# A change to a kernel

A Trainium2 kernel in raw Bass. Each change is traced through the code before it is run; then its result is given, and at the end why.

## The inputs

From the reference program:

~~~python
D_MODEL = 1024
BATCH = 1
SEQ = 256
DEPTH = 2
DEC_BATCH = 8
DEC_SEQ = 4
PAST_LEN = 1024
PAGE_SIZE = 128
HEAD_DIM = 64
A_HEADS = 6
A_BRANCHES = ((128, 1), (512, 4), (2048, 16))
A_MAX_WINDOW = 2048
B_HEADS = 10
B_KV_HEADS = 2
B_BLOCK = 256
B_TOPK = 3
Q_CHUNK = 128
C_WIDTH = 512
C_GROUP = 16
C_GROUPS = C_WIDTH // C_GROUP
C_STATE = 64
D_HEADS = 8
D_Q_LORA = 256
D_KV_LORA = 128
D_NOPE = 64
D_ROPE = 32
D_VDIM = 64
ROPE_THETA = 10000.0
P_HEADS = 8
P_NKEYS = 128
P_EXPERTS = P_NKEYS * P_NKEYS
P_DKEY = 256
P_TOPK = 16
P_CHUNK = 256
EPS = 1e-6
N_EVEN = (DEPTH + 1) // 2
N_ODD = DEPTH // 2
EVEN_IN = 3 * A_HEADS * HEAD_DIM + B_HEADS * HEAD_DIM + 2 * B_KV_HEADS * HEAD_DIM
EVEN_OUT = (A_HEADS + B_HEADS) * HEAD_DIM
ODD_IN = C_WIDTH + D_Q_LORA + D_KV_LORA + D_ROPE
ODD_OUT = C_WIDTH + D_HEADS * D_VDIM
kernel_name = 'hybrid_dilated_moba_s5_mla_peer_step'
F32 = jnp.float32
~~~

The reference program's inputs, by name, type and shape:

~~~text
x_prompt: float32 [1, 256, 1024]
x_sample: float32 [8, 4, 1024]
cache_a_k: float32 [1, 8, 1024, 6, 64]
cache_a_v: float32 [1, 8, 1024, 6, 64]
cache_b_k: float32 [1, 80, 128, 2, 64]
cache_b_v: float32 [1, 80, 128, 2, 64]
state_c_re: float32 [1, 8, 32, 64]
state_c_im: float32 [1, 8, 32, 64]
cache_d_ckv: float32 [1, 80, 128, 128]
cache_d_kpe: float32 [1, 80, 128, 32]
page_table: int32 [8, 8]
g_mix: float32 [2, 1024]
g_ffn: float32 [2, 1024]
ev_w_in: float32 [1, 1024, 2048]
ev_w_out: float32 [1, 1024, 1024]
ev_g_qa: float32 [1, 64]
ev_g_ka: float32 [1, 64]
ev_g_qb: float32 [1, 64]
ev_g_kb: float32 [1, 64]
od_w_in: float32 [1, 1024, 928]
od_w_out: float32 [1, 1024, 1024]
s5_a_re: float32 [1, 32, 64]
s5_a_im: float32 [1, 32, 64]
s5_log_dt: float32 [1, 32]
s5_b_re: float32 [1, 32, 64, 16]
s5_b_im: float32 [1, 32, 64, 16]
s5_c_re: float32 [1, 32, 16, 64]
s5_c_im: float32 [1, 32, 16, 64]
s5_d: float32 [1, 512]
s5_w_glu: float32 [1, 512, 512]
s5_b_glu: float32 [1, 512]
mla_g_cq: float32 [1, 256]
mla_g_ckv: float32 [1, 128]
mla_w_uq: float32 [1, 256, 768]
mla_w_uk: float32 [1, 128, 512]
mla_w_uv: float32 [1, 128, 512]
mla_g_qn: float32 [1, 64]
mla_g_qr: float32 [1, 32]
mla_g_kn: float32 [1, 64]
mla_g_kr: float32 [1, 32]
peer_w_q: float32 [2, 1024, 2048]
peer_k1: float32 [2, 8, 128, 128]
peer_k2: float32 [2, 8, 128, 128]
peer_u: float32 [2, 16384, 1024]
peer_v: float32 [2, 16384, 1024]
~~~

## The kernel

This version passes the check below. Parts that the changes do not touch are left out, as marked.

~~~python
import math
import numpy as np
import concourse.bass as bass
from concourse import mybir
from contextlib import ExitStack
F32 = mybir.dt.float32
F32R = mybir.dt.float32r
BF16 = mybir.dt.bfloat16
U32 = mybir.dt.uint32
I32 = mybir.dt.int32
ALU = mybir.AluOpType
ACT = mybir.ActivationFunctionType
AX = mybir.AxisListType.X
ds = bass.ds
P = 128
D = 1024
KC = D // P
SEQ, DEC_B, DEC_T = 256, 8, 4
NS = DEC_B * DEC_T
NT = SEQ + NS
TILES = ((0, P, 0), (1, P, P), (2, NS, SEQ))
PAST, PAGE = 1024, 128
PAGES = PAST // PAGE
HD = 64
AH, BH, BKV = 6, 10, 2
GQ = BH // BKV
NORMED = 2 * AH + BH + BKV
# ... lines 28 to 33 left out
DH, DN, DR = 8, 64, 32
DQK = DN + DR
CQ, CKV = 256, 128
SCH, SG2 = 16, 8
PH, TOPK, NK = 8, 16, 128
# ... lines 39 to 50 stand in the diff
    return max([n for n in range(e) if high_slot(n) == high_slot(e)], default=-1)
EPS = 1e-6
# ... lines 53 to 61 left out
class Carver:
    def __init__(self, regions, base, size):
        self.region, self.size, self.at = regions[base], size, 0
    def skip_to(self, at):
        self.at = at
        return self
    def take(self, *shape, parts=P, dt=F32):
        n = int(np.prod(shape)) // (2 if dt is BF16 else 1)
        assert self.at + n <= self.size, (self.at, n, self.size)
        v = self.region[0:parts, self.at:self.at + n]
        self.at += n
        if dt is not F32:
            v = v.bitcast(dt)
        if len(shape) == 2:
            v = v.rearrange("p (a b) -> p a b", b=shape[1])
        if len(shape) == 3:
            v = v.rearrange("p (a b c) -> p a b c", b=shape[1], c=shape[2])
        if len(shape) == 4:
            v = v.rearrange("p (a b c d) -> p a b c d", b=shape[1], c=shape[2], d=shape[3])
        return v
# ... lines 82 to 84 left out
def build(nc, I, O, stop=4):
    ctx = ExitStack()
    with ctx:
        sems = {}
        def sem(name):
            if name not in sems:
                sems[name] = ctx.enter_context(nc.semaphore(name))
            return sems[name]
        R1_0, R1_N = 6112, 19800
        R2_0, R2_N = R1_0 + R1_N, 19000
        RING_0, RING_N = R2_0 + R2_N, 8192
        base = (nc.sbuf_base + 31) // 32 * 32
        arena = {at: ctx.enter_context(nc.sbuf_tensor(name, [P, n], F32))
                 for name, at, n in (("keep", 0, R1_0), ("region1", R1_0, R1_N), ("region2", R2_0, R2_N), ("ring", RING_0, RING_N))}
        def tile_at(name, shape, at, dt=F32, parts=P):
            return nc.alloc_sbuf_tensor_at(name, [parts] + shape, dt, offset=base + 4 * at)[(slice(None),) * (1 + len(shape))]
        banks = [ctx.enter_context(nc.psum_tensor(f"bank{i}", [P, 512], F32)) for i in range(8)]
# ... lines 102 to 106 left out
        before = keep.take(NBLK, NBLK)
# ... lines 108 to 138 left out
        r3 = Carver(arena, RING_0, RING_N)
# ... lines 140 to 170 left out
        HID_AT, HT_AT = 5960, 3 * D
        HB = [HID_AT + k * ROWS * NT for k in range(5)]
# ... lines 173 to 213 left out
        class Row:
            def __init__(self, at, end):
                self.at, self.end = at, end
            def take(self, name, *shape, parts=P, dt=F32):
                v = tile_at(name, list(shape), self.at, dt, parts)
                self.at += (int(np.prod(shape)) + 7) // 8 * 8
                assert self.at <= self.end, (name, self.at, self.end)
# ... lines 221 to 227 stand in the diff
        Z2 = lat.take("z2", 3, CQ + CKV + DR)
        PT_SD = tile_at("mla_sample_probs_t", [PAGES + 1, P], lat.at)
# ... lines 230 to 252 stand in the diff
        ZG = tile_at("glu_in", [4, NT], BU0)
        SGM = tile_at("glu_gate", [4, NT], BU0 + 4 * NT)
        states.at += 4096
        STMP = states.take("s5_sample_tmp", 4, SCH, DEC_B)
        KPEN = states.take("kpe_new", NS, parts=DR)
        TBLDN = states.take("mask_new", 2, NS)
        RKN = states.take("key_scale_new", DH, DEC_T)
        RKNX = states.take("key_scale_new_x", NS)
        mid = Row(R2_0 + 3264, R2_0 + 15552)
        kt0 = mid.at
# ... lines 263 to 265 left out
        S_SD = tile_at("mla_sample_scores", [PAST + NS], kt0 + 4 * PAGES * P)
# ... lines 267 to 272 left out
        BU2 = late.at
        late.at += 2048
        Y = late.take("s5_out", 4, NT)
        OSD = late.take("mla_sample_out", P)
        CT = late.take("mla_sample_ct", DH, NS)
# ... lines 278 to 284 stand in the diff
        S0 = end.take("s5_state", 2, SCH, DEC_B)
        DSKIP = end.take("s5_skip", 4)
# ... lines 287 to 298 left out
        r3 = Carver(arena, RING_0, RING_N)
# ... lines 300 to 306 left out
        SIN = r3.take(3, DR // 2)
        W_UK = r3.take(512)
        W_UV = r3.take(512)
# ... lines 310 to 318 stand in the diff
        DB, AB = banks[0:4], banks[4:8]
        d_full, d_free, a_full, a_free = (sem(n) for n in ("dve_bank_full", "dve_bank_free", "act_bank_full", "act_bank_free"))
        block = ctx.enter_context(nc.Block())
        def live(n):
            return stop >= n
        def pages_of(queue, dst, src, b, name, first=0, count=PAGES):
            for j in range(count):
                at = b * PAGES + first + j
                page = queue.value_load(pages[0:1, at:at + 1], min_val=0, max_val=src.shape[0] - 1)
                queue.dma_start(dst[:, j, :], src[ds(page, 1), :, :].rearrange("a p n -> (a p) n")).then_inc(sem(name), 16)
        @block.sync
        def _(sp):
            nst = [0]
            def load(out, in_, name):
                sp.dma_start(out, in_).then_inc(sem(name), 16)
            def store(out, in_):
                sp.dma_start(out, in_).then_inc(sem("stored"), 16)
# ... lines 336 to 363 left out
            sp.wait_ge(sem("pages_loaded"), 16)
            pages_of(sp, KVS[1], I["pool_kv"], 1, "kvb_loaded1")
            sp.wait_ge(sem("prompt0_done"), 16)
# ... lines 367 to 369 left out
            sp.wait_ge(sem("q_spread"), 1)
            pages_of(sp, KVS[3], I["pool_kv"], 3, "kvb_loaded3")
            sp.wait_ge(sem("sample0_done"), 1)
# ... lines 373 to 375 left out
            for b in (5, 7):
                sp.wait_ge(sem("sample0_done"), b // 2)
                pages_of(sp, KVS[b % 4], I["pool_kv"], b, f"kvb_loaded{b % 4}")
            sp.wait_ge(sem("sample0_done"), 4)
# ... lines 380 to 382 left out
            def peer_loads(l):
                sp.wait_ge(sem("x_updated"), 2 * l + 1)
# ... lines 385 to 389 left out
                sp.wait_ge(sem("h_ready"), 6 * (2 * l + 2))
                for e in range(NK):
                    if e == 3:
                        sp.wait_ge(sem("peer_q_ready"), 16 * (l + 1))
                        sp.wait_ge(sem("h_split"), l + 1)
                    if e >= 4:
                        sp.wait_ge(sem("hidden_full"), l * NK + e - 3)
                    load(US[e % 4], I["peer_ut"][l, e], f"u_loaded{e % 4}")
                if l == 0 and live(3):
# ... lines 399 to 405 stand in the diff
                peer_loads(0)
            if live(3):
                sp.wait_ge(sem("x_updated"), 2)
# ... lines 409 to 424 left out
                sp.wait_ge(sem("h_ready"), 18)
                load(W_UQ, I["mla_w_uq"], "w_uq_loaded")
                sp.wait_ge(sem("latents_ready"), 3)
# ... lines 428 to 432 left out
                sp.wait_ge(sem("qct_ready"), 10)
# ... lines 434 to 448 stand in the diff
                sp.wait_ge(sem("quarter_ready"), 4)
# ... lines 450 to 454 left out
            if live(4):
                sp.wait_ge(sem("oc_ready"), 4)
                sp.wait_ge(sem("pages_used"), 4)
                load(W_QS[1][0], I["peer_w_q"][1, :, :, 0:512], "w_q_loaded0")
                peer_loads(1)
            for n, t in enumerate((2, 0, 1)):
                sp.wait_ge(sem("x_tile_updated"), 9 + n + 1)
# ... lines 462 to 465 left out
            sp.wait_ge(sem("stored"), nst[0])
        @block.gpsimd
        def _(pool):
# ... lines 469 to 494 left out
            if live(3):
                pool.wait_ge(sem("qct_ready"), 10)
                for b in (2, 3):
# ... lines 498 to 512 stand in the diff
                peer(1)
        @block.tensor
        def _(pe):
            nd, na = [0], [0]
            def to_dve():
                if nd[0] >= 4:
                    pe.wait_ge(d_free, nd[0] - 3)
                nd[0] += 1
                return DB[(nd[0] - 1) % 4]
            def to_act():
                if na[0] >= 4:
                    pe.wait_ge(a_free, na[0] - 3)
                na[0] += 1
                return AB[(na[0] - 1) % 4]
            def mm(out, pairs):
                for n, (lhsT, rhs) in enumerate(pairs):
                    ins = pe.matmul(out, lhsT, rhs, start=(n == 0), stop=(n == len(pairs) - 1))
                return ins
            def norm(k):
                for t, rows, _ in TILES:
                    pe.wait_ge(sem("h_tok_ready"), 3 * k + t + 1)
                    for c in range(2):
# ... lines 535 to 538 left out
                        ins.then_inc(d_full, 1)
            def prompt_attention(units, name, q_of, k_of, v_of, probs, pt):
                def scores(u):
# ... lines 542 to 547 left out
                    ins.then_inc(d_full, 1)
# ... lines 549 to 583 left out
            def out_projection(l, OT):
# ... lines 585 to 607 left out
                for c in range(KC):
                    for g in range(4):
                        ins = pe.matmul(bank[NS * g:NS * g + NS, 0:256], OT[:, c, SEQ:NT], columns(c, 256 * g, 256), start=(c == 0), stop=(c == KC - 1),
                                        skip_group_check=True)
# ... lines 612 to 614 left out
            def peer(l):
# ... lines 616 to 682 left out
                def pick(q):
# ... lines 684 to 690 left out
                    ins.then_inc(sem("picked_full"), 1)
                def values(q):
                    kind, j = GROUPS[q]
                    if q == NGR - 32:
                        pe.wait_ge(sem("x_tile_updated"), 6 * l + 4)
# ... lines 696 to 707 left out
                    else:
                        for h in range(2):
                            for i in range(4):
# ... lines 711 to 716 stand in the diff
                for k in (4, 6, 7):
                    clear(banks[k])
# ... lines 719 to 728 stand in the diff
                for c in range(2):
                    bank = to_dve()
                    for j in range(4):
                        ins = pe.transpose(bank[:, j * P:j * P + P], X[:, t, (4 * c + j) * P:(4 * c + j + 1) * P], ident)
                    ins.then_inc(d_full, 1)
            for t in range(2):
                pe.wait_ge(sem("h_ready"), 2 * (t + 1))
                for n in range(4):
                    pe.wait_ge(sem(f"w_in0_loaded{n}"), 16)
                    bank = to_act()
                    mm(bank[:, :], [(HT[:, c, t * P:t * P + P], W_IN0[:, c, 512 * n:512 * n + 512]) for c in range(KC)]).then_inc(a_full, 1)
                if t == 0:
                    pe.wait_ge(sem("h_tok_ready"), 3)
                    for c in range(2):
# ... lines 743 to 745 left out
                        ins.then_inc(d_full, 1)
            pe.wait_ge(sem("h_ready"), 6)
            bank = to_act()
            for c in range(KC):
                for g in range(4):
                    ins = pe.matmul(bank[NS * g:NS * g + NS, :], HT[:, c, SEQ:NT], W_IN0[:, c, 512 * g:512 * g + 512], start=(c == 0), stop=(c == KC - 1),
                                    skip_group_check=True)
            ins.then_inc(a_full, 1)
# ... lines 754 to 756 left out
            for t, rows, a in TILES:
                pe.wait_ge(sem("heads_normed"), t + 1)
                for c in range(NORMED // 4):
# ... lines 760 to 763 left out
                    ins.then_inc(a_full, 1)
# ... lines 765 to 852 left out
            def odd():
                pe.wait_ge(sem("x_tile_updated"), 6)
# ... lines 855 to 867 left out
                for c in range(KC):
                    for g in range(4):
                        ins = pe.matmul(bank[NS * g:NS * g + NS, 0:104], HT[:, c, SEQ:NT], W_IN1[:, c, 512 + 104 * g:616 + 104 * g], start=(c == 0), stop=(c == KC - 1),
                                        skip_group_check=True)
# ... lines 872 to 892 left out
                def states_in(g):
                    for s in range(4 * g, 4 * g + 4):
                        rows = slice(32 * (s % 4), 32 * (s % 4) + 32)
                        for k in range(2):
                            bank = to_act()
                            pe.matmul(bank[:, 0:SEQ], BT[rows, k, g, :], UT[rows, g, 0:SEQ], start=True, stop=True).then_inc(a_full, 1)
# ... lines 899 to 901 left out
                for g in range(4):
                    for k in range(2):
                        for q in range(4):
                            rows = slice(32 * q, 32 * q + 32)
                            ins = pe.matmul(four[q][:, (4 * k + g) * NS:(4 * k + g) * NS + NS], BT[rows, k, g, :], UT[rows, g, SEQ:NT], start=True, stop=True)
                            if g == 3 and k == 1:
                                ins.then_inc(a_full, 1)
                for t, rows, a in TILES:
                    pe.wait_ge(sem("qk_ready"), t + 1)
                    for src in (Q, KCAT):
                        if src is KCAT and t == 2:
                            continue
                        for c in range(2):
# ... lines 915 to 917 left out
                            ins.then_inc(a_full, 1)
# ... lines 919 to 927 left out
                bank = to_dve()
# ... lines 929 to 953 stand in the diff
                    for q in range(4):
                        rows = slice(32 * q, 32 * q + 32)
                        ins = mm(bank[rows, 0:SEQ], [(CBD[:, k, 4 * g + q, :], BU[g][:, k, q, :]) for k in range(2)])
                    ins.then_inc(d_full, 1)
                def sample_states_out():
                    pe.wait_ge(sem("samples_ready"), 1)
                    bank = to_dve()
                    for g in range(4):
                        for q in range(4):
                            rows = slice(32 * q, 32 * q + 32)
                            ins = mm(bank[rows, NS * g:NS * g + NS], [(CBD[:, k, 4 * g + q, :], BUS[:, k, 4 * g + q, :]) for k in range(2)])
                    ins.then_inc(d_full, 1)
# ... lines 966 to 971 stand in the diff
                            if r == 1:
                                pe.wait_ge(sem("kpp_loaded_by_pool1"), 16 * PAGES * 2)
                        for c in range(2):
# ... lines 975 to 980 left out
                            ins.then_inc(d_full, 1)
# ... lines 982 to 987 left out
                    ins.then_inc(d_full, 1)
                def latent_turn(r):
                    pe.wait_ge(sem("sd_exp"), r + 1)
                    for c0 in range(0, PAGES + 1, 4):
                        bank = to_act()
                        for c in range(c0, min(c0 + 4, PAGES + 1)):
                            w = P if c < PAGES else NS
                            ins = pe.transpose(bank[0:w, (c - c0) * P:(c - c0 + 1) * P], S_SD[:, c * P:c * P + w], ident)
                        ins.then_inc(a_full, 1)
                def latent_values(r):
                    pe.wait_ge(sem(f"values_loaded{r}"), 16 * 2 * PAGES)
                    pe.wait_ge(sem(f"values_loaded_by_pool{r}"), 16 * 2 * PAGES)
                    pe.wait_ge(sem("sd_pt"), 3 * (r + 1))
                    bank = to_dve()
                    for i in range(4):
                        rows = slice(32 * i, 32 * i + 32)
                        ins = mm(bank[rows, 0:P], [(PT_SD[:, k, rows], CKPV[4 * r + i][:, k, :]) for k in range(PAGES)]
                                 + [(PT_SD[0:NS, PAGES, rows], Z2[0:NS, 2, CQ:CQ + CKV])])
                        ins.then_inc(sem("pages_used"), 1)
                    pe.wait_ge(sem("pages_used"), 4 * (r + 1))
                    pe.nop().then_inc(d_full, 1)
                def latent_out_turn(r):
# ... lines 1010 to 1037 stand in the diff
                    ins = pe.matmul(bank[0:NS, h * HD:h * HD + HD], CT[:, h, :], W_UV[:, h * HD:h * HD + HD], start=True, stop=True)
                ins.then_inc(d_full, 1)
# ... lines 1040 to 1047 left out
        def _(act):
            nf, chain, done = [0], [0], {}
            def full():
                act.wait_ge(a_full, nf[0] + 1)
                nf[0] += 1
                return AB[(nf[0] - 1) % 4]
            def link(ins):
                chain[0] += 1
                ins.then_inc(sem("act_step"), 1)
                act.wait_ge(sem("act_step"), chain[0])
            def copy_out(out, src, name):
                link(act.copy(out, src))
                act.nop().then_inc(a_free, 1)
                act.nop().then_inc(sem(name), 1)
            def norm(k):
# ... lines 1063 to 1073 left out
                act.activation(rinv, rinv, ACT.Sqrt).then_inc(sem("norm_rinv"), 1)
# ... lines 1075 to 1077 left out
                    act.wait_ge(sem("x_tile_updated"), 6 * l + t + 1)
# ... lines 1079 to 1140 left out
            act.nop().then_inc(a_free, 1)
            act.nop().then_inc(sem("z_ready"), 4)
# ... lines 1143 to 1153 left out
            for n in range(len(SUNITS) + 1):
                if n >= 1:
                    chunks = AKC if SUNITS[n - 1][0] == "a" else PAGES
                    for c0 in range(0, chunks + 1, 4):
# ... lines 1158 to 1163 left out
                        act.nop().then_inc(a_free, 1)
                    act.nop().then_inc(sem("sample0_pt"), 1)
# ... lines 1166 to 1171 left out
            act.nop().then_inc(sem("ot_ready0"), 1)
# ... lines 1173 to 1175 left out
            act.activation(S5P[:, 3, :], S5P[:, 2, :], ACT.Exp).then_inc(sem("s5_mag"), 1)
            act.wait_ge(sem("s5_factors_made"), 1)
# ... lines 1178 to 1183 stand in the diff
                    copy_out(BT[:, k, :, :].rearrange("p a b -> p (a b)"), full()[:, :], "s5_bt_ready")
                act.wait_ge(sem("odd_small_loaded"), 16 * 16)
# ... lines 1186 to 1191 left out
                act.nop().then_inc(a_free, 1)
                act.nop().then_inc(sem("z2_ready"), 1)
                for m in range(4):
                    copy_out(UT[:, m, :], full()[:, 0:NT], "ut_ready")
                    if m < 3:
                        rows = TILES[m][1]
                        act.wait_ge(sem("latent_var"), m + 1)
                        act.activation(ST8I[0:rows, m, 0:3], ST8[0:rows, m, 0:3], ACT.Sqrt).then_inc(sem("latent_rinv"), 1)
# ... lines 1200 to 1203 left out
                def qk_root(t):
                    rows = TILES[t][1]
                    act.wait_ge(sem("qk_var"), t + 1)
                    act.activation(ST8I[0:rows, t, 0:24], ST8[0:rows, t, 0:24], ACT.Sqrt).then_inc(sem("qk_rinv"), 1)
# ... lines 1208 to 1226 left out
                units = [(p, qt) for p in range(4) for qt in range(2)]
                exps_prompt(units, "prompt1", S_D, P_D, SCALE_D)
# ... lines 1229 to 1245 stand in the diff
                def latent_turn(r):
                    for c0 in range(0, PAGES + 1, 4):
                        bank = full()
                        if c0 < PAGES:
                            link(act.copy(PT_SD[:, c0:c0 + 4, :].rearrange("p a b -> p (a b)"), bank[:, :]))
                        else:
# ... lines 1252 to 1280 stand in the diff
                act.nop().then_inc(a_free, 1)
                act.wait_ge(sem("oc_ready"), 4)
                act.nop().then_inc(sem("ot_ready1"), 1)
# ... lines 1284 to 1288 left out
        def _(dve):
            nf, chain = [0], [0]
            def full():
                dve.wait_ge(d_full, nf[0] + 1)
                nf[0] += 1
                return DB[(nf[0] - 1) % 4]
            def free():
                dve.nop().then_inc(d_free, 1)
            def step(ins):
                chain[0] += 1
                ins.then_inc(sem("dve_step"), 1)
            def settle():
                dve.wait_ge(sem("dve_step"), chain[0])
            def link(ins):
                step(ins)
                settle()
            def say(name, n=1):
                dve.nop().then_inc(sem(name), n)
            def TT(out, a, b, op):
                link(dve.tensor_tensor(out, a, b, op))
            def TS(out, a, s1, s2, op0, op1=None):
                link(dve.tensor_scalar(out, a, s1, s2, op0, op1) if op1 is not None else dve.tensor_scalar(out, a, s1, None, op0))
# ... lines 1311 to 1363 left out
                    say("x_tile_updated")
# ... lines 1365 to 1417 left out
            def s5_angles():
# ... lines 1419 to 1426 left out
                TS(par[5], par[5], PI_DOWN, -PI_DOWN, ALU.min, ALU.max)
                TS(par[6], par[5], -1.0, None, ALU.mult)
# ... lines 1429 to 1434 stand in the diff
                TT(par[12], par[7], par[9], ALU.mult)
                TS(par[13], par[11], -1.0, None, ALU.add)
# ... lines 1437 to 1443 left out
                TT(par[15], par[15], par[14], ALU.mult)
                TT(par[16], par[12], par[0], ALU.mult)
# ... lines 1446 to 1452 stand in the diff
            def s5_turns(hf, n):
                S, m = slice(SG2 * hf, SG2 * hf + SG2), 2 ** min(n, 6 + (n - 6) // 2)
# ... lines 1455 to 1471 left out
            def peer(l):
# ... lines 1473 to 1536 left out
                def one_hot(q):
                    n = l * NGR + q
                    dve.wait_ge(sem("i1_spread"), n + 1)
                    if n >= 2:
                        dve.wait_ge(sem("picked_full"), n - 1)
                    dve.tensor_scalar(OH1[:, q % 2].rearrange("p i k -> p (i k)"), banks[q % 2][:, :], pcol, None, ALU.is_equal).then_inc(sem("one_hot_ready"), 1)
                def weights(q):
                    n = l * NGR + q
                    toks = group_tokens(GROUPS[q])
                    dve.wait_ge(sem("picked_full"), n + 1)
# ... lines 1547 to 1554 left out
                def add_tile(t, last):
# ... lines 1556 to 1560 left out
                    else:
                        for h in range(2):
                            x = X[:, t, 512 * h:512 * h + 512]
                            TT(x, x, banks[6 - 2 * t + h][:, :], ALU.add)
                    say("x_tile_updated")
                lasts = {NS // 4 - 1: 2, NS // 4 + 31: 0, NS // 4 + 63: 1}
                for q in range(NGR + 2):
                    if q < NGR:
                        one_hot(q)
                    if 1 <= q <= NGR:
                        weights(q - 1)
                    if q - 2 in lasts:
                        add_tile(lasts[q - 2], q - 2)
                    if l == 0:
# ... lines 1575 to 1580 stand in the diff
                        if 0 <= n < 20:
# ... lines 1582 to 1587 stand in the diff
            dve.wait_ge(sem("gain_loaded"), 16)
# ... lines 1589 to 1613 left out
            half = NORMED // 2
# ... lines 1615 to 1684 left out
            def sample_second(n, kind, r):
                dve.wait_ge(sem("sample0_exp"), n + 1)
                total = SUM1[:, n % 2:n % 2 + 1]
# ... lines 1688 to 1717 left out
            def odd():
# ... lines 1719 to 1744 left out
                for t, rows, a in TILES:
# ... lines 1746 to 1766 left out
                    if t < 2:
                        kn = KCAT[R, t, :, 0:DN]
                        TT(kn, kr, bc(ST8I[R, t, 8:16], 2, DN), ALU.mult)
# ... lines 1770 to 1779 stand in the diff
                say("qg_ready")
                for k in range(DH):
                    step(dve.tensor_copy(QPE[0:DR, :, k, :], QCT[DN:DQK, k, SEQ:NT].rearrange("p (b t) -> p b t", t=DEC_T)))
# ... lines 1783 to 1809 left out
                def sample_states():
# ... lines 1811 to 1820 left out
                    for k in range(2):
# ... lines 1822 to 1836 stand in the diff
                    free()
                    say("y_ready")
                def out_of_sample_states():
                    bank = full()
                    for g in range(4):
                        STT(Y[:, g, SEQ:NT], UT[:, g, SEQ:NT], DSKIP[:, g:g + 1], bank[:, NS * g:NS * g + NS], ALU.mult, ALU.add)
                    free()
                    say("y_ready")
                def absorbed_queries():
                    kp = S_SD[0:NS, 0:DR]
                    link(dve.tensor_copy(kp, Z2[0:NS, 2, CQ + CKV:]))
                    link(dve.transpose(KPEN, kp))
                    link(dve.tensor_copy(RKN[0:NS], bc(ST8I[0:NS, 2, 8:16], 2, DEC_T)))
                    bank = full()
                    link(dve.tensor_copy(QABS.rearrange("p b h t -> p h b t"), bank[:, 0:DH * NS].rearrange("p (h b t) -> p h b t", h=DH, t=DEC_T)))
                    free()
                    say("qabs_ready")
# ... lines 1854 to 1860 stand in the diff
                        TT(S_SD[:, 512 * c:512 * c + 512], S_SD[:, 512 * c:512 * c + 512], bank[:, :], ALU.add)
                        free()
# ... lines 1863 to 1872 left out
                def latent_out(r):
                    dve.wait_ge(sem("sd_exp"), r + 1)
                    link(dve.reciprocal(SUM1[:, 0:1], SUM1[:, 0:1]))
                    bank = full()
                    TS(OSD, bank[:, 0:P], SUM1[:, 0:1], None, ALU.mult)
                    free()
                    say("osd_ready")
                def latent_out_turned(r):
                    bank = full()
                    link(dve.tensor_copy(CT[:, :, 16 * r:16 * r + 16].rearrange("p h (i t) -> p i h t", t=DEC_T),
                                         bank[:, 0:P].rearrange("p (i h t) -> p i h t", i=4, t=DEC_T)))
# ... lines 1884 to 1925 stand in the diff
                say("o1_sample_ready")
# ... lines 1927 to 1932 left out
def lay_out(x):
# ... lines 1934 to 2030 left out
    half = DR // 2
# ... lines 2032 to 2062 left out
    ins = {n: nc.dram_tensor(f"in_{n}", a.shape, mybir.dt.from_np(a.dtype), kind="ExternalInput").ap() for n, a in arrays.items()}
# ... lines 2064 to 2073 left out
~~~

## The check

Each version is built for the chip and then run in the instruction-level simulator with its race detector on. The run must end, and the outputs must be finite and agree with the reference within bounds. A version can fail by a data race, a semaphore race, a deadlock, NaN or inf, wrong values, a read of memory that it has not written, or a refusal by the build. The simulator fills memory that was never written with NaN and refuses most reads of bytes that still belong to an earlier tile. The race detector takes semaphore waits and drains, with what follows from them, as order. Queue order serves between TensorE's matmuls and transposes, except in the row-tile case below; on another engine it does not order a compute instruction's write after an earlier compute instruction's read, whatever the distance. It also counts as data races, when nothing orders them, two engines on one PSUM bank and 32-partition quadrant, reads included; two matmuls from different row tiles of one tiling mode into one bank and quadrant; and two Pool instructions in which different Q7 cores both read or both write the same 16 partitions, the cores being counted from each operand's start partition. A wait on an engine's compute instruction covers its earlier compute instructions. Most reads of SBUF or PSUM bytes last written under another tensor's name are refused, padding included.

## Change 1, to the kernel above

~~~diff
--- before.py
+++ after.py
@@ -39,12 +39,15 @@
 ROWS = 32
 POOL_ROWS = 60
 EXPS_AT, TURN_AT = 44, 56
+NORMS_AT, NORMS_N = 46, 64
 NVS = 9
 GROUPS = [("sample", q) for q in range(NS // 4)] + [(t, j) for t in range(2) for j in range(32)]
 NGR = len(GROUPS)
 def group_tokens(g):
     kind, j = g
     return [SEQ + 4 * j + i for i in range(4)] if kind == "sample" else [P * kind + 32 * i + j for i in range(4)]
+def norm_group(n):
+    return NORMS_AT + n // 3
 def high_slot(e):
     return e % 3 if e < POOL_ROWS else e % 2
 def high_free_after(e):
@@ -221,7 +224,7 @@
                 return v
         E = [tile_at(f"s5_turns{hf}", [2, SG2, SEQ], HB[hf]) for hf in range(2)]
         E_TMP = tile_at("s5_turns_tmp", [2, SG2, P], HB[2])
-        BSC_TMP = tile_at("s5_b_tmp", [2, SCH, 32], HB[2] + 8192)
+        BSC = tile_at("s5_b_scaled", [2, SCH, 32], HB[2] + 8192)
         BBD = tile_at("s5_b", [2, SCH, 32], HB[1] + 8192)
         lat = Row(HB[0] + 4096, HB[1])
         UT = lat.take("s5_in", 4, NT)
@@ -230,23 +233,27 @@
         BUS = tile_at("s5_sample_states", [2, SCH, NS], lat.at)
         CQT = lat.take("cq_t", 2, NT)
         SQL = lat.take("latent_squares", 416)
-        BSC = tile_at("s5_b_scaled", [2, SCH, 32], HB[0] + 8192)
-        after = Row(lat.at - 416 - 2 * NT + (PAGES + 1) * P, HB[1])
-        KSQ = [after.take(f"key_squared{n}", 512) for n in range(2)]
-        QABS = after.take("q_abs", DEC_B, DH, DEC_T)
+        BSC_TMP = tile_at("s5_b_tmp", [2, SCH, 32], HB[0] + 8192)
+        after = Row(lat.at - 416 - 2 * NT + (PAGES + 1) * P, HB[0] + 8192)
+        TBLD = after.take("mla_mask", 384)
+        RK = [tile_at(f"key_scale{r}", [PAST], at) for r, at in enumerate((HB[0] + 8192, HB[1] + 8192))]
+        KSQ = [tile_at(f"key_squared{n}", [512], HB[3] + 512 * n) for n in range(2)]
+        KSQ += [tile_at(f"key_squared{2 + n}", [512], HB[3] + 3072 + 512 * n) for n in range(2)]
+        CKN = [tile_at(f"ckv_t_norm{n}", [4, 4, P], at) for n, at in enumerate((HB[2] + 2048, HB[3] + 1024))]
+        W_UKN = tile_at("w_uk_norm", [512], HB[3] + 8576)
+        SUMW = tile_at("sum_columns", [4, DH * DEC_T], HB[3] + 9088)
         heads = Row(HB[1] + 4096, HB[2])
         sq = Row(heads.at, heads.at + 2048)
         SQH = sq.take("qk_squares", 1280)
         RTT = sq.take("rope_tmp", 4, DH, DR // 2)
         T12 = [tile_at(f"s5_tmp{k}", [4, SEQ], heads.at + 1024 * k) for k in range(2)]
         XR = [tile_at(f"s5_turned{k}", [4, SEQ], heads.at + 2048 + 1024 * k) for k in range(2)]
-        KSQ += [tile_at(f"key_squared{2 + n}", [512], heads.at + 4096 + 512 * n) for n in range(2)]
         W_OUT1 = [tile_at(f"w_out1_{n}", [KC, 512], at) for n, at in enumerate((HB[1], heads.at))]
         S_D = heads.take("mla_scores", 2, 512)
         P_D = heads.take("mla_probs", 2, 512)
         PT_D = heads.take("mla_probs_t", 2, 4, P)
-        O1 = heads.take("mla_out", 3, 512)
-        TBLD = heads.take("mla_mask", 384)
+        O1 = heads.take("mla_out", 2, 512)
+        assert heads.at <= HB[1] + 8192
         W_IN1 = tile_at("w_in1", [KC, ODD_IN], HB[2])
         states = Row(HB[2], R2_0 + 3264)
         BU0, BU1 = states.at, states.at + 2048
@@ -278,7 +285,7 @@
         CBD = mid.take("s5_c", 2, SCH, 32)
         BU = [tile_at(f"s5_states{g}", [2, 4, SEQ], at) for g, at in enumerate((BU0, BU1, BU2, BU0))]
         CKT_AT = [kt0 + 1024 * i for i in range(4)] + [HB[0] + 1024 * i for i in range(4)]
-        CKV_AT = [BU1, BU1 + 1024, kt0 + 2048, kt0 + 3072, kt0, kt0 + 1024, BU2, BU2 + 1024]
+        CKV_AT = [RING_0, RING_0 + 1024, kt0 + 2048, kt0 + 3072, kt0, kt0 + 1024, BU1, BU1 + 1024]
         CKPT = [tile_at(f"ckv_t_pages{b}", [PAGES, P], at) for b, at in enumerate(CKT_AT)]
         CKPV = [tile_at(f"ckv_pages{b}", [PAGES, P], at) for b, at in enumerate(CKV_AT)]
         end = Row(R2_0 + 15552, HB[3] + 8192)
@@ -310,9 +317,10 @@
         W_UKT = r3.take(DH, P, parts=DN)
         W_GLU = r3.take(4, 512)
         r3 = Carver(arena, RING_0, RING_N)
-        RK = r3.take(2, PAST)
-        SUMW = r3.take(4, DH * DEC_T)
+        r3.skip_to(2048)
+        QABS = r3.take(DEC_B, DH, DEC_T)
         KPP0 = r3.take(PAGES, P)
+        assert RING_0 + r3.at <= RING_0 + 3 * D + 416
         r3.skip_to(0)
         W_UQ = r3.take(2, DH * DQK)
         RT = r3.take(4, DH, DR // 2)
@@ -399,7 +407,15 @@
                     sp.wait_ge(sem("picked_full"), NS // 4)
                     load(S5P[:, 0:3, :], I["s5_par"], "s5_par_loaded")
                     load(BBD, I["s5_b"], "s5_b_loaded")
+                    load(W_UKN, I["mla_w_uk"], "s5_b_loaded")
+                    sp.wait_ge(sem("picked_full"), NS // 4 + 32)
+                    for k in range(4):
+                        if k >= 2:
+                            sp.wait_ge(sem("keys_projected"), 16 * (k - 1))
+                        for i in range(4):
+                            pages_of(sp, CKN[k % 2][:, i], I["pool_ckv"][:, :, 0:P], 4 * (k // 2) + i, f"norm_pages_loaded{k % 2}", 4 * (k % 2), 4)
                     sp.wait_ge(sem("s5_factors_made"), 3)
+                    sp.wait_ge(sem("keys_projected"), NORMS_N)
                     sp.wait_ge(sem("v_used"), NGR)
                     load(W_IN1, I["od_w_in"], "w_in1_loaded")
             if live(2):
@@ -434,15 +450,14 @@
                 for b in (0, 1):
                     pages_of(sp, CKPT[b], I["pool_ckv"][:, :, 0:P], b, "latents_loaded0")
                 load(TBLDN, I["tbldn"], "tbldn_loaded")
-                sp.wait_ge(sem("quarter_ready"), 2)
-                for b in (4, 5):
-                    pages_of(sp, CKPT[b], I["pool_ckv"][:, :, 0:P], b, "latents_loaded1")
-                sp.wait_ge(sem("y_ready"), 2)
                 for b in (0, 1):
                     pages_of(sp, CKPV[b], I["pool_ckv"][:, :, P:2 * P], b, "values_loaded0")
                 sp.wait_ge(sem("sd_scores"), 1)
                 for b in (4, 5):
                     pages_of(sp, KPP0[DR * (b - 4):DR * (b - 3)], I["pool_kpe"], b, "kpp_loaded1")
+                sp.wait_ge(sem("quarter_ready"), 2)
+                for b in (4, 5):
+                    pages_of(sp, CKPT[b], I["pool_ckv"][:, :, 0:P], b, "latents_loaded1")
                 for b in (4, 5):
                     pages_of(sp, CKPV[b], I["pool_ckv"][:, :, P:2 * P], b, "values_loaded1")
                 sp.wait_ge(sem("samples_ready"), 1)
@@ -498,15 +513,15 @@
                     pages_of(pool, CKPT[b], I["pool_ckv"][:, :, 0:P], b, "latents_loaded_by_pool0")
                 for b in range(4):
                     pages_of(pool, KPP0[DR * b:DR * b + DR], I["pool_kpe"], b, "kpp_loaded0")
-                pool.wait_ge(sem("quarter_ready"), 2)
-                for b in (6, 7):
-                    pages_of(pool, CKPT[b], I["pool_ckv"][:, :, 0:P], b, "latents_loaded_by_pool1")
                 pool.wait_ge(sem("sd_scores"), 1)
                 for b in (2, 3):
                     pages_of(pool, CKPV[b], I["pool_ckv"][:, :, P:2 * P], b, "values_loaded_by_pool0")
                 for b in (6, 7):
                     pages_of(pool, KPP0[DR * (b - 4):DR * (b - 3)], I["pool_kpe"], b, "kpp_loaded_by_pool1")
-                pool.wait_ge(sem("y_ready"), 4)
+                pool.wait_ge(sem("quarter_ready"), 2)
+                for b in (6, 7):
+                    pages_of(pool, CKPT[b], I["pool_ckv"][:, :, 0:P], b, "latents_loaded_by_pool1")
+                pool.wait_ge(sem("y_ready"), 3)
                 for b in (6, 7):
                     pages_of(pool, CKPV[b], I["pool_ckv"][:, :, P:2 * P], b, "values_loaded_by_pool1")
             if live(4):
@@ -711,6 +726,30 @@
                                 ins = pe.matmul(banks[6 - 2 * kind + h][32 * i:32 * i + 32, :], WZ[:, 4 * (q % 4) + i, 31 - j:63 - j],
                                                 VS[(4 * q + i) % NVS][:, 512 * h:512 * h + 512], start=False, stop=False, skip_group_check=True)
                     ins.then_inc(sem("v_used"), 1)
+                def key_projection(n):
+                    k, m, i = n // 16, n % 16 // 4, n % 4
+                    if n == 0:
+                        pe.wait_ge(sem("x_tile_updated"), 6 * l + 5)
+                        pe.wait_ge(sem("s5_b_loaded"), 32)
+                    if n % 16 == 0:
+                        pe.wait_ge(sem(f"norm_pages_loaded{k % 2}"), 256 * (k // 2 + 1))
+                    if n >= 1:
+                        pe.wait_ge(sem("key_squares"), n)
+                    pe.matmul(banks[6][:, :], W_UKN[:, m * P:m * P + P], CKN[k % 2][:, i].rearrange("p j n -> p (j n)"),
+                              start=True, stop=True).then_inc(sem("keys_projected"), 1)
+                def key_sum(n):
+                    k, m, i = n // 16, n % 16 // 4, n % 4
+                    if n % 16 == 0 and k >= 1:
+                        pe.wait_ge(sem("key_vars"), k)
+                    pe.wait_ge(sem("key_squares"), n + 1)
+                    pe.matmul(banks[7][32 * i:32 * i + 32, :], SUMW[:, m, :], KSQ[n % 4], start=(m == 0), stop=(m == 3),
+                              skip_group_check=True).then_inc(sem("key_squares_used"), 1)
+                def key_norms(q, third):
+                    n = 3 * (q - NORMS_AT) + third
+                    if l == 0 and 1 <= n <= NORMS_N:
+                        key_sum(n - 1)
+                    if l == 0 and 0 <= n < NORMS_N:
+                        key_projection(n)
                 pe.wait_ge(d_free, nd[0])
                 pe.wait_ge(sem("gelu_done"), (l + 1) * NK)
                 pe.wait_ge(sem("zeros_ready"), l + 1)
@@ -719,10 +758,13 @@
                 for q in range(NGR + 2):
                     if q < NGR:
                         spread_i1(q)
+                    key_norms(q, 0)
                     if 1 <= q <= NGR:
                         pick(q - 1)
+                    key_norms(q, 1)
                     if q >= 2:
                         values(q - 2)
+                    key_norms(q, 2)
             pe.wait_ge(sem("ident_loaded"), 16)
             for t in range(2):
                 pe.wait_ge(sem(f"x_loaded{t}"), 16)
@@ -929,25 +971,6 @@
                 for h in range(DH):
                     ins = pe.matmul(bank[:, h * NS:h * NS + NS], W_UKT[:, h, :], QG[:, h, :], start=True, stop=True)
                 ins.then_inc(d_full, 1)
-                def key_norms(r, c):
-                    done = 32 * r + 16 * c
-                    pe.wait_ge(sem(f"latents_loaded{r}"), 16 * 2 * PAGES)
-                    pe.wait_ge(sem(f"latents_loaded_by_pool{r}"), 16 * 2 * PAGES)
-                    for m in range(5):
-                        if m < 4:
-                            for i in range(4):
-                                bank = to_act()
-                                pe.matmul(bank[:, :], W_UK[:, m * P:m * P + P], CKPT[4 * r + i][:, 4 * c:4 * c + 4, :].rearrange("p j n -> p (j n)"),
-                                          start=True, stop=True).then_inc(a_full, 1)
-                        if m == 1:
-                            total = to_dve()
-                        if m >= 1:
-                            for i in range(4):
-                                pe.wait_ge(sem("key_squares"), done + 4 * (m - 1) + i + 1)
-                                pe.matmul(total[32 * i:32 * i + 32, :], SUMW[:, m - 1, :], KSQ[i], start=(m == 1), stop=(m == 4),
-                                          skip_group_check=True).then_inc(sem("key_squares_used"), 1)
-                    pe.wait_ge(sem("key_squares_used"), done + 16)
-                    pe.nop().then_inc(d_full, 1)
                 def states_out(g):
                     pe.wait_ge(sem("quarter_ready"), g + 1)
                     bank = to_dve()
@@ -966,6 +989,8 @@
                 def latent_scores(r):
                     if r == 0:
                         pe.wait_ge(sem("qabs_ready"), 1)
+                    pe.wait_ge(sem(f"latents_loaded{r}"), 16 * 2 * PAGES)
+                    pe.wait_ge(sem(f"latents_loaded_by_pool{r}"), 16 * 2 * PAGES)
                     for lat in (True, False):
                         if not lat:
                             pe.wait_ge(sem(f"kpp_loaded{r}"), 16 * PAGES * (4 - 2 * r))
@@ -1010,28 +1035,27 @@
                     pe.wait_ge(sem("osd_ready"), r + 1)
                     bank = to_dve()
                     pe.transpose(bank[:, 0:P], OSD, ident).then_inc(d_full, 1)
-                key_norms(0, 0)
+                latent_scores(0)
+                sample_states_out()
+                latent_turn(0)
+                latent_values(0)
                 states_out(0)
                 states_in(3)
-                key_norms(0, 1)
+                latent_out_turn(0)
                 states_out(1)
-                sample_states_out()
-                latent_scores(0)
-                key_norms(1, 0)
-                latent_turn(0)
-                states_out(2)
-                latent_values(0)
-                states_out(3)
-                key_norms(1, 1)
-                latent_out_turn(0)
                 latent_scores(1)
-                pe.wait_ge(sem("zg_ready"), 4)
-                for m in range(4):
-                    bank = to_act()
-                    mm(bank[:, 0:NT], [(W_GLU[:, c, m * P:m * P + P], ZG[:, c, :]) for c in range(4)]).then_inc(a_full, 1)
                 latent_turn(1)
                 latent_values(1)
+                states_out(2)
                 latent_out_turn(1)
+                states_out(3)
+                glu = [to_act() for _ in range(4)]
+                for c in range(4):
+                    pe.wait_ge(sem("zg_ready"), c + 1)
+                    for m in range(4):
+                        ins = pe.matmul(glu[m][:, 0:NT], W_GLU[:, c, m * P:m * P + P], ZG[:, c, :], start=(c == 0), stop=(c == 3))
+                        if c == 3:
+                            ins.then_inc(a_full, 1)
                 pe.wait_ge(sem("ct_ready"), 2)
                 bank = to_dve()
                 for h in range(DH):
@@ -1178,6 +1202,22 @@
             act.activation(S5P[:, 7, :], S5P[:, 4, :], ACT.Exp).then_inc(sem("s5_mag"), 1)
             act.activation(S5P[:, 8, :], S5P[:, 6, :], ACT.Sin).then_inc(sem("s5_mag"), 1)
             act.activation(S5P[:, 9, :], S5P[:, 5, :], ACT.Sin).then_inc(sem("s5_mag"), 1)
+            def key_square(n):
+                act.wait_ge(sem("keys_projected"), n + 1)
+                if n >= 4:
+                    act.wait_ge(sem("key_squares_used"), n - 3)
+                act.activation(KSQ[n % 4], banks[6][:, :], ACT.Square).then_inc(sem("key_squares"), 1)
+            def key_root(k):
+                act.wait_ge(sem("key_vars"), k + 1)
+                half = RK[k // 2][:, 512 * (k % 2):512 * (k % 2) + 512]
+                act.activation(half, half, ACT.Sqrt).then_inc(sem("key_roots"), 1)
+            if live(3):
+                for n in range(NORMS_N):
+                    if n >= 16 and n % 16 == 8:
+                        key_root(n // 16 - 1)
+                    key_square(n)
+                key_root(3)
+                act.wait_ge(sem("key_squares_used"), NORMS_N)
             def odd():
                 norm(2)
                 for k in range(2):
@@ -1229,17 +1269,6 @@
                 for t in range(2):
                     copy_out(OT1[:, 4:8, t * P:t * P + P], full()[:, :].rearrange("p (j n) -> p j n", n=P), "ot1_prompt")
                 states_in(2)
-                def key_squares(n0):
-                    for n in range(n0, n0 + 8):
-                        bank = full()
-                        if n >= 4:
-                            act.wait_ge(sem("key_squares_used"), n - 3)
-                        link(act.activation(KSQ[n % 4], bank[:, :], ACT.Square))
-                        act.nop().then_inc(a_free, 1)
-                        act.nop().then_inc(sem("key_squares"), 1)
-                def key_root(r):
-                    act.wait_ge(sem("key_vars"), r + 1)
-                    act.activation(RK[:, r, :], RK[:, r, :], ACT.Sqrt).then_inc(sem("key_roots"), 1)
                 def latent_exp(r):
                     act.wait_ge(sem("sd_scores"), r + 1)
                     act.activation(S_SD, S_SD, ACT.Exp, bias=MX1[:, 0:1], scale=SCALE_D, accum_out=SUM1[:, 0:1]).then_inc(sem("sd_exp"), 1)
@@ -1252,29 +1281,19 @@
                             link(act.copy(PT_SD[0:NS, PAGES, :], bank[0:NS, 0:P]))
                         act.nop().then_inc(a_free, 1)
                         act.nop().then_inc(sem("sd_pt"), 1)
-                key_squares(0)
-                key_squares(8)
+                latent_exp(0)
+                latent_turn(0)
                 states_in(3)
-                key_squares(16)
-                key_squares(24)
-                key_root(0)
-                key_squares(32)
-                latent_exp(0)
-                key_squares(40)
-                latent_turn(0)
-                key_squares(48)
-                act.wait_ge(sem("y_ready"), 5)
+                latent_exp(1)
+                latent_turn(1)
                 for m in range(4):
+                    act.wait_ge(sem("y_ready"), m + 2)
                     act.activation(ZG[:, m, :], Y[:, m, :], ACT.Gelu_apprx_tanh).then_inc(sem("zg_ready"), 1)
-                key_squares(56)
-                key_root(1)
-                latent_exp(1)
                 for m in range(4):
                     bank = full()
                     link(act.activation(SGM[:, m, :], bank[:, 0:NT], ACT.Sigmoid, bias=BGLU[:, m:m + 1]))
                     act.nop().then_inc(a_free, 1)
                     act.nop().then_inc(sem("sgm_ready"), 1)
-                latent_turn(1)
                 act.wait_ge(sem("qabs_ready"), 1)
                 bank = full()
                 link(act.copy(OT1[:, 4:8, SEQ:NT], bank[:, :].rearrange("p (j n) -> p j n", n=P)[:, :, 0:NS]))
@@ -1429,6 +1448,21 @@
                 TT(par[6], par[6], par[5], ALU.max)
                 TS(par[6], par[6], -1.0, math.pi / 2, ALU.mult, ALU.add)
                 say("s5_factors_made")
+            def sum_columns():
+                link(dve.memset(SUMW, 0.0))
+                for h in range(DH):
+                    step(dve.memset(SUMW[HD * (h % 2):HD * (h % 2) + HD, h // 2, DEC_T * h:DEC_T * h + DEC_T], 1.0))
+                settle()
+            def key_vars(k):
+                dve.wait_ge(sem("key_squares_used"), 16 * k + 16)
+                TS(RK[k // 2][:, 512 * (k % 2):512 * (k % 2) + 512], banks[7][:, :], 1.0 / DN, EPS, ALU.mult, ALU.add)
+                say("key_vars")
+            def key_scales(k, part):
+                if part == 0:
+                    dve.wait_ge(sem("key_roots"), k + 1)
+                at = 512 * (k % 2) + 256 * part
+                scales = RK[k // 2][:, at:at + 256]
+                link(dve.reciprocal(scales, scales))
             def s5_factors():
                 dve.wait_ge(sem("s5_mag"), 4)
                 TT(par[11], par[7], par[8], ALU.mult)
@@ -1446,7 +1480,7 @@
                 TT(par[17], par[13], par[1], ALU.mult)
                 TT(par[16], par[16], par[17], ALU.subtract)
                 TT(par[16], par[16], par[14], ALU.mult)
-                dve.wait_ge(sem("s5_b_loaded"), 16)
+                dve.wait_ge(sem("s5_b_loaded"), 32)
                 f = [bc(par[15], 2, 32), bc(par[16], 2, 32)]
                 cmul([BSC[:, 0], BSC[:, 1]], f, [BBD[:, 0], BBD[:, 1]], [BSC_TMP[:, k] for k in range(2)])
                 say("s5_factors_made")
@@ -1575,6 +1609,7 @@
                         first = NS // 4 + 2
                         if q == first:
                             s5_angles()
+                            sum_columns()
                         if q == first + 1:
                             s5_factors()
                         n = q - (first + 32)
@@ -1582,6 +1617,12 @@
                             s5_turns(n // 10, n % 10)
                         if n == 20:
                             say("s5_factors_made")
+                        for k in range(4):
+                            at = norm_group(16 * k + 16) + 1
+                            if q == at:
+                                key_vars(k)
+                            if q in (at + 1, at + 2):
+                                key_scales(k, q - at - 1)
                 say("x_updated")
             link(dve.memset(ss, 1.0))
             say("ss_set")
@@ -1770,10 +1811,6 @@
                         TT(kn, kn, bc(GKN[R], 1, DH), ALU.mult)
                         link(dve.tensor_copy(KCAT[R, t, :, DN:DQK], bc(Z2[R, t, CQ + CKV:], 1, DH)))
                     say("qk_ready")
-                link(dve.memset(SUMW, 0.0))
-                for h in range(DH):
-                    step(dve.memset(SUMW[HD * (h % 2):HD * (h % 2) + HD, h // 2, DEC_T * h:DEC_T * h + DEC_T], 1.0))
-                settle()
                 TS(CBD[:, 1], CBD[:, 1], -1.0, None, ALU.mult)
                 dve.wait_ge(sem("qct_ready"), 10)
                 link(dve.tensor_scalar(QG, QCT[0:DN, :, SEQ:NT], GKNP, None, ALU.mult))
@@ -1822,15 +1859,6 @@
                         step(dve.tensor_copy(LASTS[:, k], BUS[:, k, :, DEC_T - 1:NS:DEC_T]))
                     settle()
                     say("samples_ready")
-                def key_vars(r, c):
-                    bank = full()
-                    TS(RK[:, r, 512 * c:512 * c + 512], bank[:, :], 1.0 / DN, EPS, ALU.mult, ALU.add)
-                    free()
-                    if c == 1:
-                        say("key_vars")
-                def key_scales(r):
-                    dve.wait_ge(sem("key_roots"), r + 1)
-                    link(dve.reciprocal(RK[:, r, :], RK[:, r, :]))
                 def out_of_states(g):
                     bank = full()
                     STT(Y[:, g, 0:SEQ], UT[:, g, 0:SEQ], DSKIP[:, g:g + 1], bank[:, 0:SEQ], ALU.mult, ALU.add)
@@ -1854,7 +1882,7 @@
                 def latent_scores(r):
                     for c in range(2):
                         bank = full()
-                        TT(S_SD[:, 512 * c:512 * c + 512], RK[:, r, 512 * c:512 * c + 512], bank[:, :], ALU.mult)
+                        TT(S_SD[:, 512 * c:512 * c + 512], RK[r][:, 512 * c:512 * c + 512], bank[:, :], ALU.mult)
                         free()
                     for c in range(2):
                         bank = full()
@@ -1884,42 +1912,36 @@
                     free()
                     say("ct_ready")
                 dve.wait_ge(sem("ot1_prompt"), 2)
+                absorbed_queries()
+                sample_states()
+                dve.wait_ge(sem("tbldn_loaded"), 16)
+                latent_scores(0)
+                out_of_sample_states()
                 states_turn(0)
                 states_scan(0)
                 states_turn_back(0)
-                absorbed_queries()
                 states_turn(1)
+                latent_out(0)
+                out_of_states(0)
                 states_scan(1)
                 states_turn_back(1)
-                key_vars(0, 0)
-                out_of_states(0)
-                sample_states()
+                latent_out_turned(0)
                 states_turn(2)
-                key_vars(0, 1)
                 out_of_states(1)
-                out_of_sample_states()
                 states_scan(2)
-                key_scales(0)
-                dve.wait_ge(sem("tbldn_loaded"), 16)
-                latent_scores(0)
                 states_turn_back(2)
+                latent_scores(1)
                 states_turn(3)
-                key_vars(1, 0)
                 states_scan(3)
+                latent_out(1)
                 out_of_states(2)
                 states_turn_back(3)
-                latent_out(0)
+                latent_out_turned(1)
                 out_of_states(3)
-                key_vars(1, 1)
-                latent_out_turned(0)
-                key_scales(1)
-                latent_scores(1)
                 for m in range(4):
                     dve.wait_ge(sem("sgm_ready"), m + 1)
                     TT(OT1[:, m, :], ZG[:, m, :], SGM[:, m, :], ALU.mult)
                     say("oc_ready")
-                latent_out(1)
-                latent_out_turned(1)
                 bank = full()
                 link(dve.tensor_copy(S_SD[0:NS, 0:512], bank[0:NS, :]))
                 free()
~~~

### Trace

1. The hunks in order.
   - Constants: `NORMS_AT` 46, `NORMS_N` 64, `norm_group(n)` = 46 + n//3.
   - SBUF layout: BSC and BSC_TMP swap; TBLD, RK, KSQ, QABS, KPP0 and O1 move or shrink; CKN, W_UKN and a named SUMW are added; CKPV[0,1] go to the ring and CKPV[6,7] to BU1.
   - SP: loads W_UKN and four rounds of pages into CKN (`norm_pages_loaded0/1`), and waits on `keys_projected`. Latent and value loads are reordered.
   - Pool: loads reordered, with `y_ready` 3 instead of 4.
   - PE: `key_projection` (bank 6), `key_sum` (bank 7) and `key_norms` join the peer loop. The old `key_norms` goes, and the latent order and GLU change.
   - ACT: `key_square` and `key_root` run before `odd`; ZG waits on `y_ready` m + 2.
   - DVE: `sum_columns`, `key_vars` and `key_scales` join the peer loop, and the odd order changes.

2. Layout arithmetic. HB[k] = 5960 + 9216k, so HB[0..3] are 5960, 15176, 24392 and 33608. CKN[0] covers HB[2]+2048..4096 and follows E_TMP's 2048. CKN[1] covers HB[3]+1024..3072, and the KSQ tiles take 0..1024 and 3072..4096 there. W_UKN covers 8576..9088 and SUMW 9088..9216. These are disjoint. The heads row takes four times 1024 and ends at HB[1]+8192 exactly, so its assert holds. Row `after` starts at HB[0]+7648 and TBLD ends at 8032, below 8192. The ring ends at 2048 + 256 + 1024 = 3328, below 3488. Space is settled.

3. Does RK overwrite anything live? RK[0] shares bytes with BSC_TMP and RK[1] with BBD. `s5_factors` reads both at DVE q = 11, while `key_vars` writes far later on the same engine behind linked steps. That closes. BSC at HB[2]+8192 lies past W_IN1, which has 8 × 928 = 7424 elements.

4. Are banks 6 and 7 free for the projections? Tile 0 uses banks 6 and 7 (`banks[6 - 2 * kind + h]`), and tile 1 uses 4 and 5. `key_projection(0)` waits `x_tile_updated` 5, which the DVE says after tile 0's add at q = 41. The PE reaches n = 0 at q = 46, so that wait can be met.

5. The KSQ handshake. `key_projection(n)` waits `key_squares` n, `key_square(n)` waits `keys_projected` n + 1 and, from n = 4, `key_squares_used` n − 3. `key_sum(n)` waits `key_squares` n + 1. At n = 0: project, square, then sum on the next third. At n = 4: `key_sum(0)` precedes `key_projection(1)`, so used ≥ 1 is long reached. This ring turns.

6. CKN reload. Rounds 0 and 1 bring 4 × 4 × 16 = 256 each. Round 2 waits `keys_projected` 16 and reuses CKN[0]; the PE waits 256 × 2 on that semaphore. The counts agree.

7. `key_sum` and `key_vars` share bank 7. Can the PE's wait on `key_vars` be met where it stands? `key_sum(n)` has `if n % 16 == 0 and k >= 1: pe.wait_ge(sem("key_vars"), k)`. The first such call is `key_sum(16)`, k = 1. `key_norms` sets n = 3(q − 46) + third and calls `key_sum(n − 1)`, so n = 17, giving q = 51, third = 2.

8. The PE at q = 51 issues, in order: `spread_i1(51)`; `key_norms(51,0)` with n = 15; `pick(50)`; `key_norms(51,1)` with n = 16, which does `key_sum(15)` and `key_projection(16)`; `values(49)`; then `key_norms(51,2)`, which waits `key_vars` ≥ 1. `pick(51)` is issued only in iteration q = 52 (`pick(q - 1)`), behind that wait.

9. The DVE says `key_vars` for k = 0 when `q == at`, with at = norm_group(16) + 1 = 46 + 5 + 1 = 52. In that iteration the loop first runs `one_hot(52)` and `weights(51)`. The printed lines are `dve.wait_ge(sem("i1_spread"), n + 1)`, needing 53, and in `weights` `dve.wait_ge(sem("picked_full"), n + 1)`, needing 52. Only after them come `key_vars(0)` and its `say("key_vars")`.

10. Does some other producer supply `picked_full` 52? `pick(q)` ends with `ins.then_inc(sem("picked_full"), 1)`, once per group. SP's use of `picked_full` NS // 4 = 8 for the eight sample groups agrees. After `pick(50)` the count is 51. The 52nd belongs to `pick(51)`, which sits on the PE queue behind the blocked wait. The definition of `spread_i1` is left out, but `picked_full` alone is enough.

11. The cycle is then: PE at q = 51 waits for `key_vars` 1; DVE at q = 52 waits for `picked_full` 52, and `key_vars` 1 comes after it; `pick(51)` comes after the PE wait. Could the PE pass its wait and run ahead? The Trainium skill's page on the chip's big picture says each engine has its own instruction stream and program counter and engines meet only through semaphores. The blocking wait is in the PE's own stream, so later PE instructions stay behind it. Nothing else increments `key_vars` in the printed code.

12. Later rounds, for comparison. k = 1: `key_sum(32)` is at n = 33, q = 57, third 0, before `pick(56)`, while DVE at = 57 runs `weights(56)` first. k = 2: `key_sum(48)` is at n = 49, q = 62, third 1, before `pick(62)`, and DVE at = 63 needs `picked_full` 63. The same shape repeats.

13. In `odd`, ZG lies at BU0, as does BU[3]. ACT now writes `ZG[:, 0, :]` after only `y_ready` 2, behind `latent_turn(1)`. `states_out(3)` on the PE still has to read `BU[3][:, 0, 0, :]`, with its result counted at `y_ready` 5. No printed wait orders that write after the read, so an unordered access exists there too, but in a part reached only after the peer loop of layer 0.

14. Reordered odd banks: PE fills scores(0), sample, values(0), states 0, out turn 0, states 1, scores(1), values(1), states 2, out turn 1, states 3. The DVE drains in that same order, so this part brings no further stall.

15. Forecast: the stall between `key_sum(16)` and `weights(51)` is certain on every schedule and comes in the first peer layer. The ZG overlap would come later and would not be reached. The run should stop with PE and DVE waiting on each other.

Verdict before the run: it deadlocks (chance of passing: 3 in 100).

### Result

The version deadlocked.

~~~text
DeadlockException: Deadlock detected!
simulate(): machine quiescent with 5 timeline(s) still parked — deadlock:
  Core 0: DVE waits for PE, PE waits for DVE.
  Core 0: DVE is stuck at I-25503 (EventSemaphore, just before kernel.py:1576): i1_spread (Sem204) is 52 and must be >= 53. PE I-13929 (Matmult, kernel.py:696) would add 1, but comes 6 instructions after I-13921, where PE is stuck; 91 more instructions would add to it.
  Core 0: PE is stuck at I-13921 (EventSemaphore, just before kernel.py:745): key_vars (Sem209) is 0 and must be >= 1. DVE I-25548 (EventSemaphore, just before kernel.py:1576) would add 1, but comes 28 instructions after I-25503, where DVE is stuck; 3 more instructions would add to it.
  Core 0: SP is stuck at I-1628 (TensorLoad, kernel.py:335): keys_projected (Sem148) is 17 and must be >= 32. PE I-13924 (Matmult, kernel.py:738) would add 1, but comes 2 instructions after I-13921, where PE is stuck; 46 more instructions would add to it.
  Core 0: PL is stuck at I-4762 (RegisterMove, just before kernel.py:505): v_used (Sem150) is 50 and must be >= 51. PE I-13956 (Matmult, kernel.py:726) would add 1, but comes 25 instructions after I-13921, where PE is stuck; 93 more instructions would add to it.
  Core 0: ACT is stuck at I-21971 (EventSemaphore, just before kernel.py:1209): keys_projected (Sem148) is 17 and must be >= 18. PE I-13924 (Matmult, kernel.py:738) would add 1, but comes 2 instructions after I-13921, where PE is stuck; 46 more instructions would add to it.
~~~

## Trying a fix

Steps 7 to 11 found this. The PE holds at `key_vars` 0 of 1; the DVE stops one wait earlier than step 9's `picked_full`, in `one_hot(52)`, at `i1_spread` 52 of 53. `key_vars(k)` must move one group earlier. Step 13's `ZG` overlap is mended too.

~~~diff
--- before.py
+++ after.py
@@ -1288,5 +1288,5 @@
                 latent_turn(1)
                 for m in range(4):
-                    act.wait_ge(sem("y_ready"), m + 2)
+                    act.wait_ge(sem("y_ready"), 5)
                     act.activation(ZG[:, m, :], Y[:, m, :], ACT.Gelu_apprx_tanh).then_inc(sem("zg_ready"), 1)
                 for m in range(4):
@@ -1620,5 +1620,5 @@
                         for k in range(4):
                             at = norm_group(16 * k + 16) + 1
-                            if q == at:
+                            if q == at - 1:
                                 key_vars(k)
                             if q in (at + 1, at + 2):
~~~

`key_vars` now runs at q = 51, 56, 62 and 67; each such DVE iteration needs only picks before the PE's next `key_vars` wait. `key_scales` keeps its groups, where the projections that `key_root` needs stay reachable. `y_ready` 5 puts every ZG write after the last read of `BU[3]`, and the DVE reaches it without later ACT work. Left-out waits in `weights` and the unrun odd layer are the main risk. Chance of passing: 77 in 100.

The patched version passed the check.

The run confirms that the loops no longer block each other and that the odd layer passes; the patched version was not run on a chip. The patch cures the cycle. "one wait earlier" is a miscount: between the wait for `i1_spread` 53 and the wait for `picked_full` 52 stands the wait of `one_hot(52)` for `picked_full` 51, which is met. "needs only picks" is false: `i1_spread` q + 1 and `key_squares_used` 16k + 16 are needed too. "must move one group earlier" is too strong: before `one_hot(52)` would serve. `y_ready` 5 gives up the per-quarter overlap; no run tested that hunk alone. Moving `ZG` off BU0 would keep the overlap, if other bytes are free then, which the printed lines do not settle.

## Why change 1 failed

The deciding rule is that an increment helps a waiting engine only if every wait before it in the other engine's stream can be met without anything that the waiting engine issues after its own wait, be it directly or through a third engine. It follows from the code's loops and from each engine running its own stream in order. Before the change the peer loops held no `key_vars` wait. The sums were formed in `odd`, handed over through the `d_full` and `d_free` counts, and the PE never waited for `key_vars`.

For `ZG`, when one engine reads a tile and another engine writes a second tile on the same bytes, waits must order the write after the last read. The old `y_ready` 5 supplied it. A chip would hang as well: the Trainium skill's hang-debugging page lists an unsatisfiable set of semaphore waits as a cause.

The trace in hindsight. The forecast was right. Steps 7 to 9 decided it, and the printed counts confirm the PE position of step 8. Step 11, "DVE at q = 52 waits for `picked_full` 52", and step 15, "between `key_sum(16)` and `weights(51)`", name the second obstacle; the DVE stops earlier and does not reach `weights(51)`. Step 10 set the `i1_spread` wait aside because the body of `spread_i1` is left out; the message supplies it.

The second fault of step 13 follows from the printed lines, since `ZG` shares BU0 with `BU[3]`, but no run showed it.

To carry over. When a wait is added to one engine's unrolled loop and its increment to another engine's loop, find the iteration of each and list every wait that the second engine meets before the increment; none may depend, directly or through a third engine, on anything that the first engine issues after its own wait.
